# A change to a kernel

A Trainium2 kernel in raw Bass. Each change is traced through the code before it is run; then its result is given, and at the end why.

## The inputs

From the reference program:

~~~python
D_MODEL = 1024
BATCH = 1
SEQ = 512
DEPTH = 2
CHUNK = 64
Q_BLOCK = 128
ROPE_THETA = 10000.0
EPS = 1e-6
NEG_INF = -1e30
A_HEADS = 8
A_KV_HEADS = 2
A_HEAD_DIM = 64
A_WINDOW = 128
A_WIN_CHUNKS = A_WINDOW // CHUNK
MLA_HEADS = 8
MLA_Q_RANK = 256
MLA_KV_RANK = 128
MLA_NOPE = 64
MLA_ROPE = 32
MLA_V = 64
FOX_HEADS = 8
FOX_HEAD_DIM = 64
N_BRANCH = 3
BRANCH_WIDTH = 512
P_HEADS = 8
P_NKEYS = 128
P_EXPERTS = P_NKEYS * P_NKEYS
P_DKEY = 128
P_HALF = P_DKEY // 2
P_TOPK = 16
P_TOKEN_BLOCK = 128
IN_SIZES = (A_HEADS * A_HEAD_DIM, A_KV_HEADS * A_HEAD_DIM, A_KV_HEADS * A_HEAD_DIM,
            MLA_Q_RANK, MLA_KV_RANK, MLA_ROPE,
            FOX_HEADS * FOX_HEAD_DIM, FOX_HEADS * FOX_HEAD_DIM, FOX_HEADS * FOX_HEAD_DIM, FOX_HEADS,
            N_BRANCH * D_MODEL)
IN_COLS = sum(IN_SIZES)
kernel_name = "hybrid_chunk_causal_swa_mla_fox_peer"
~~~

The reference program's inputs, by name, type and shape:

~~~text
x: float32 [1, 512, 1024]
c: float32 [1, 1024]
w_ada: float32 [2, 1024, 6144]
b_ada: float32 [2, 6144]
norm1_g: float32 [2, 1024]
norm2_g: float32 [2, 1024]
w_in: float32 [2, 1024, 5800]
b_gate: float32 [2, 3072]
b_forget: float32 [2, 8]
swa_sink: float32 [2, 8]
swa_qnorm: float32 [2, 64]
swa_knorm: float32 [2, 64]
mla_q_norm: float32 [2, 256]
mla_w_q_up: float32 [2, 256, 768]
mla_kv_norm: float32 [2, 128]
mla_w_kv_up: float32 [2, 128, 1024]
mla_qnorm: float32 [2, 96]
mla_knorm: float32 [2, 96]
fox_qnorm: float32 [2, 64]
fox_knorm: float32 [2, 64]
w_branch: float32 [2, 3, 512, 1024]
w_out: float32 [2, 1024, 1024]
peer_w_q: float32 [2, 1024, 1024]
peer_sub_keys: float32 [2, 2, 128, 64]
peer_u: float32 [2, 16384, 1024]
peer_v: float32 [2, 16384, 1024]
~~~

## The kernel

This version passes the check below. Parts that the changes do not touch are left out, as marked.

~~~python
from contextlib import ExitStack
import numpy as np
import concourse.bass as bass
from concourse import mybir
F32 = mybir.dt.float32
F32R = mybir.dt.float32r
BF16 = mybir.dt.bfloat16
U32 = mybir.dt.uint32
ALU = mybir.AluOpType
ACT = mybir.ActivationFunctionType
AX = mybir.AxisListType
ds = bass.ds
LAYERS = 2
D = 1024
T = 512
KT = D // 128
TT = T // 128
# ... lines 18 to 25 left out
TOKENS = 32
SPARSE = 128
DENSE = T - SPARSE
# ... lines 29 to 33 left out
COLUMNS = {"query": 6, "select": 12, "route": 24, "rest": 8}
# ... lines 35 to 93 left out
    def __init__(self, sem, per_step, credit=8):
        self.sem = sem
# ... lines 96 to 102 left out
    def at(self, stage, layer, step, n):
        return layer * self.per_layer + step * self.per_step.get(stage, 0) + (self.base[stage] + n)
# ... lines 105 to 107 left out
    def begin(self, stage, layer, step, start=0):
# ... lines 109 to 120 left out
    def end(self, without=0):
# ... lines 122 to 125 left out
VECTOR_LINKS = {"ada": 1, "norm1": 1, "swa_kv": 4, "swa": 27, "mla_c": 6, "mla": 12, "fox": 8, "gates": 4, "norm2": 1,
                "query": 82, "select": 51}
PREPARE_LINKS = {"swa": 2, "mla": 4, "fox": 0}
SCALAR_LINKS = {"norm1": 1, "mla_c": 2, "norm2": 1}
def build_trunk(nc, x_t, stream, vecs, consts, c_t, gate_tiles, z_dram, tab_u, tab_v, u_rows, v_rows, out_t, route_dram, act_dram, layers=LAYERS):
    stages = PHASES
    ctx = ExitStack()
    with ctx:
        def sb(name, shape, dt=F32):
            return ctx.enter_context(nc.sbuf_tensor(name, shape, dt))
        def sem(name):
            return ctx.enter_context(nc.semaphore(name))
        signals = []
        def signal(name, per_step, credit=8):
            signals.append(Signal(sem(name), per_step, credit))
            return signals[-1]
        C = sb("C", [128, CONST_COLS])
        V = sb("V", [128, VEC_COLS])
        ident16 = sb("ident16", [128, 128], BF16)
        masks16 = sb("masks16", [128, 512], BF16)
        xT = sb("xT", [128, KT, T])
        W = sb("W", [128, SLOTS, 1024])
        modT = sb("modT", [128, 6 * KT])
        gain = sb("gain", [128, 2 * KT])
        spare = sb("spare", [128, 4, 16])
        gq = sb("gq", [128, 3])
        ident_r = sb("ident_r", [128, 128], F32R)
# ... lines 153 to 155 left out
        arena = mixer_memory.enter_context(nc.sbuf_tensor("arena", [128, ARENA], F32))
        gate_raw = mixer_memory.enter_context(nc.sbuf_tensor("gate_raw", [128, STEP_GATES, 1024], F32))
        z_in = gate_raw[:].rearrange("p a n -> p (a n)").rearrange("p (g t) -> p g t", t=T)
        at = [0]
# ... lines 160 to 177 left out
        v_cur = carve(T, [TT, 128])
# ... lines 179 to 197 left out
        shared = 2 * 4 * 1024 + 2 * DENSE
        at[0] = shared
        q_peer = carve(2 * T, [2, T])
        sval_cur = carve(2 * TT * 2 * 16, [2, TT, 2, 16])
        sidx_cur = carve(2 * TT * 2 * 16, [2, TT, 2, 16], U32)
        rest = carve(8 * 128, [8, 128])
        sval = carve(TT * HEADS * 32, [TT, HEADS, 2, 16])
        sidx = carve(TT * HEADS * 32, [TT, HEADS, 2, 16])
# ... lines 206 to 212 left out
        at[0] = shared
        route = [carve(128 * TOKENS, [128, TOKENS]) for _ in range(2)]
        cand = carve(HEADS * 256, [HEADS, 256])
        onehot16 = carve(HEADS * 256, [HEADS * 16, 16])
        pickT = carve(3 * DENSE, [3, DENSE])
        oh_i = cand.rearrange("p h (b i) -> p (h b) i", i=128).rearrange("p (b t) i -> p b t i", t=4)
        oh_g = onehot16.rearrange("p n c -> p (n c)").rearrange("p (b t i) -> p b t i", b=4, t=4)
# ... lines 220 to 224 left out
        assert at[0] <= ARENA, at[0]
        mixer_memory.close()
        h_lo = sb("h_lo", [128, KT, T], F32R)
        h_parts = [sb("h_hi", [128, KT, T], F32R), h_lo]
        u_parts = [sb("u_hi", [128, 4, 1024], F32R), sb("u_lo", [128, 4, 1024], F32R)]
        act_out = sb("act_out", [128, 2, DENSE])
        a_parts = [sb("a_hi", [128, 4, DENSE], F32R), sb("a_lo", [128, 4, DENSE], F32R)]
        act_in = sb("act_in", [128, 2, 4, DENSE])
        g_cur = sb("g_cur", [128, 2, DENSE // TOKENS, 4 * TOKENS])
# ... lines 234 to 239 stand in the diff
        PS += [ctx.enter_context(nc.psum_tensor(f"bank{i}", [128, 512], F32)) for i in (6, 7)]
        P0, S0, T0, O0, NS = PS[0:2], PS[2:4], PS[4:6], PS[6], PS[7]
        def cst(name):
            a, w = CONST[name]
            return C[:, a:a + w]
        def vec(name):
            a, w = VEC[name]
            return V[:, a:a + w]
# ... lines 248 to 258 left out
        held = sem("held")
# ... lines 260 to 296 left out
        per_column = {n: len(TILES[n][1]) for n in COLUMNS}
# ... lines 298 to 303 left out
        act_stored = [Signal(sem(f"act_stored{b}"), {n: 8 * w for n, w in COLUMNS.items()}, credit=16) for b in range(2)]
        key_scores = signal("key_scores", {"query": 2})
        key_scores_read = signal("key_scores_read", {"query": 2})
        pick_shifted = signal("pick_shifted", {"select": 1})
        pick_exp = signal("pick_exp", {"select": 1})
        picks_ready = signal("picks_ready", {"select": 3})
        picks_turned = signal("picks_turned", {"picked": 1})
        picks_copied = signal("picks_copied", {"picked": 1})
        Q = DENSE // 2 // 4
        QUADS = {}
        first = 0
        for n in range(COLUMNS["route"]):
            width = 0 if n >= 22 else 3 if n % 5 == 4 else 2
# ... lines 317 to 323 stand in the diff
        route_copied = signal("route_copied", {"route": Q})
        route_stored = [Signal(sem(f"route_stored{b}"), {"route": 48}, credit=16) for b in range(2)]
        h_hi_done = sem("h_hi_done")
        h_lo_done = sem("h_lo_done")
        act_loaded = [signal(f"act_loaded{b}", {"down": 16}, credit=0) for b in range(2)]
        g_loaded = [signal(f"g_loaded{b}", {"down": 16}, credit=0) for b in range(2)]
        weighted = signal("weighted", {"down": DOWN})
        a_hi_done = signal("a_hi_done", {"down": DOWN})
        a_lo_done = signal("a_lo_done", {"down": DOWN})
# ... lines 333 to 345 left out
        vector_chain = signal("vector_chain", VECTOR_LINKS)
# ... lines 347 to 349 left out
        def enter(eng, stage, layer):
            eng.wait_ge(boundary, (layer * nstage + stages.index(stage)) * 4 + 1)
# ... lines 352 to 372 left out
        def norms(stage):
            if stage == "swa_kv":
                return [([0], 128, 64, [vec("swa_k")], [k_cur[:, 0, :]], cst("block64"), "a")]
            if stage == "swa":
                return [([0], 128, 64, [gq[:, 0:1]], [q_next["swa"][:, 0, :]], cst("block64"), "a")]
            if stage == "mla_c":
                return [([0, 1], 128, 256, [vec("cq")[:, 0:1], vec("cq")[:, 1:2]],
                         [c_lat[:, 0, :], c_lat[:, 1, :]], cst("ones"), None),
                        ([2], 128, 128, [vec("ckv")], [c_lat[:, 2, :]], cst("ones"), None)]
            if stage == "mla":
                return [([2 * e + k], 96, 96, [(gq[:, 1:2], vec("mla_k"))[k]],
                         [(q_next, k_next)[k]["mla"][:, e, :]], cst("ones"), "b")
                        for e in range(2) for k in range(2)]
            return [([k], 128, 64, [(gq[:, 2:3], vec("fox_k"))[k]], [(q_next, k_next)[k]["fox"][:, 0, :]],
                     cst("block64"), None) for k in range(2)]
# ... lines 388 to 395 left out
        def column(stage, step, n):
            return step * COLUMNS[stage] + (FIRST_COLUMN[stage] + n - (QUERY_TILES if stage == "query" else 0))
# ... lines 398 to 409 left out
        def _(sp):
# ... lines 411 to 415 left out
            with sp.Fori(0, layers) as layer:
# ... lines 417 to 420 left out
                for stage in [s for s in STAGES if s in TILES and s not in EXPERT_STAGES]:
# ... lines 422 to 432 left out
                    with sp.Fori(0, steps) as step:
                        for n, slot in enumerate(slots):
                            if stage == "gates" and n < 2:
                                sp.wait_ge(gate_open.sem, gate_open.at("gates", layer, step, 3 * n + 3 - 6))
                                sp.dma_start(z_in[:, 3 * n:3 * n + 3, :].rearrange("p g t -> p (g t)"),
                                             z_dram[:, ds(step * (6 * T) + n * (3 * T), 3 * T)]).then_inc(z_loaded[n].sem, 16)
# ... lines 439 to 446 left out
                sp.wait_ge(tile_used.sem, layer * tile_used.per_layer + (max(tenant.values()) + 1))
                sp.sem_inc(held, 1)
                for stage in COLUMNS:
# ... lines 450 to 458 left out
                def load_down(step, first=False):
                    for n, slot in enumerate(TILES["down"][1]):
                        h = n // 4
                        if n % 4 == 0:
                            sp.wait_ge(a_lo_done.sem, a_lo_done.at("down", layer, step, n + 4 - DOWN))
                            sp.dma_start(act_in[:, h].rearrange("p n t -> p (n t)"),
                                         act_dram[:, ds(step * (DOWN * DENSE) + n * DENSE, 4 * DENSE)]
                                         ).then_inc(act_loaded[h].sem, 16)
                            sp.dma_start(g_cur[:, h], route_dram[:, :, ds(step * (DOWN * TOKENS) + n * TOKENS, 4 * TOKENS)]
                                         ).then_inc(g_loaded[h].sem, 16)
                        if first and n < 4:
                            sp.wait_ge(col_lo.sem, col_lo.at("rest", layer, 0, COLUMNS["rest"] + n + 1 - 4))
# ... lines 471 to 473 left out
                for b in range(2):
                    sp.wait_ge(route_stored[b].sem, route_stored[b].at("route", layer, STEPS["route"] - 1, 48))
# ... lines 476 to 489 left out
        def _(pe):
# ... lines 491 to 536 left out
            def values(stage, layer, step, n, w, act, off, pitch, kts, src=0):
                bank = proj_bank(stage, layer, step, n)
                for t in range(TT):
                    for k in range(kts):
                        last = mm(bank[:, t * 128:(t + 1) * 128], act[:, src + k, t * 128:(t + 1) * 128],
                                  w[:, k * pitch + off:k * pitch + off + 128], start=(k == 0), stop=(k == kts - 1))
                last.then_inc(tile_used.sem, 1)
# ... lines 544 to 621 left out
            def prepare(stage, layer, step, source=None):
# ... lines 623 to 636 left out
                if stage == "mla":
                    w = tile("mla", layer, step, 0)[0]
                    def up(n):
# ... lines 640 to 646 left out
                        else:
                            mm(bank[0:64, :], w[:, 384 + 64 * e:448 + 64 * e], c_lat[:, 2, :], start=True, stop=True)
                            mm(bank[64:96, :], cst("ident")[64:96, 64:96], k_rot[64:96, :],
                               start=True, stop=True, skip_group_check=True).then_inc(proj_ready.sem, 1)
                    return [(0, do(up, 0)), (1, do(up, 1)), (2, sums_of(0)), (2, sums_of(1)),
                            (3, rotate(0)), (3, rotate(1)), (4, do(up, 2)), (4, do(up, 3)),
                            (5, sums_of(2)), (5, sums_of(3)), (6, rotate(2)), (6, rotate(3)),
                            (7, do(values, "mla", layer, step, 4, w, c_lat, 512, 0, 1, src=2))]
                def up(n):
# ... lines 656 to 658 left out
                    else:
                        values("fox", layer, step, 2, w, hT, 0, 128, KT)
# ... lines 661 to 671 left out
            with pe.Fori(0, layers) as layer:
# ... lines 673 to 680 left out
                if "swa_kv" in stages:
# ... lines 682 to 685 left out
                    values("swa_kv", layer, 0, 1, w, hT, 0, 128, KT)
# ... lines 687 to 707 left out
                if "gates" in stages:
                    enter(pe, "gates", layer)
                    with pe.Fori(0, 4) as step:
                        for g in range(6):
# ... lines 712 to 715 left out
                            last = project(PS[2 + g % 2][:], wb[:, (g % 2) * 512:(g % 2) * 512 + 512], oT[i], kts=4)
                            last.then_inc((branch_ready if g % 2 == 0 else tile_used).sem, 1)
                    leave(pe)
                if "w_out" in stages:
                    enter(pe, "w_out", layer)
                    with pe.Fori(0, 2) as step:
                        for n in range(4):
                            w = load_wait("w_out", layer, step, n)
                            pe.wait_ge(mixed.sem, earlier(mixed, "w_out", layer, step, n, 4))
                            project(PS[n][:], w, mixT).then_inc(tile_used.sem, 1)
# ... lines 726 to 728 left out
                if "experts" in stages:
                    enter(pe, "experts", layer)
                    def product(stage, step, n, first=False, quad=None):
# ... lines 732 to 734 left out
                        if quad is not None and QUADS[n]:
                            beside = dict(zip((3, 7) if len(QUADS[n]) == 2 else (2, 5, 7), [[q] for q in QUADS[n]]))
                        t0, width = (0, T) if is_query(stage, n) else (SPARSE, DENSE)
                        for k in range(KT):
# ... lines 739 to 741 left out
                            last = product3(PS[6 + n % 2][:, 0:width],
# ... lines 743 to 748 left out
                    def score_keys(step, e):
                        pe.wait_ge(col_read.sem, col_read.at("query", layer, step, e + 1))
                        pe.wait_ge(key_scores_read.sem, key_scores_read.at("query", layer, step, e - 1))
                        for c in range(2):
                            for t in range(TT):
                                last = mm(PS[2 + 2 * e + c][:, t * 128:(t + 1) * 128],
# ... lines 755 to 757 left out
                    def turn_picks(step):
                        pe.wait_ge(picks_ready.sem, picks_ready.at("select", layer, step, 3))
                        pe.wait_ge(picks_copied.sem, picks_copied.at("picked", layer, step - 1, 0))
                        for n in range(3):
                            last = nc.tensor.transpose(PS[2][:, n * 128:(n + 1) * 128], pick[:, n, :], cst("ident"))
# ... lines 763 to 771 left out
                    def select(step, former=None):
                        for n in range(12):
                            product("select", step, n)
# ... lines 775 to 782 left out
                                          start=(p == 0), stop=(p == 1))
                        last.then_inc(h_turned, 1)
                    for n in range(12):
                        product("select", 0, n)
                        if n == 5:
                            turn_h()
                    select(1)
                    with pe.Fori(2, TT) as step:
                        select(step, step - 1)
# ... lines 792 to 797 stand in the diff
                                      start=True, stop=True)
                        last.then_inc(route_product.sem, 1)
                    turn_picks(TT - 1)
                    with pe.Fori(0, STEPS["route"]) as step:
                        for n in range(COLUMNS["route"]):
                            product("route", step, n, quad=quad)
                    for n in range(COLUMNS["rest"]):
                        product("rest", 0, n)
                    def outputs(step, first=False, last_step=False):
                        for j in range(DOWN):
# ... lines 808 to 810 left out
                            for i, bank in enumerate(DENSE_BANKS):
                                t0, d0 = i // 2 * 128, i % 2 * 512
                                if opens and i == 0:
                                    pe.wait_ge(route_copied.sem, route_copied.at("route", layer, STEPS["route"] - 1, Q))
# ... lines 815 to 818 left out
                                last = product3(PS[bank][:], [a[:, j % 4, t0:t0 + 128] for a in a_parts],
# ... lines 820 to 829 left out
                    for k in range(KT):
                        last = nc.tensor.transpose(pair[:, k * 128:(k + 1) * 128],
                                                   gathered_rows[:, 0, k * 128:(k + 1) * 128], cst("ident"))
                    last.then_inc(sparse_turned, 1)
                    for i, bank in enumerate(DENSE_BANKS):
                        pe.wait_ge(y_copied, layer * 6 + (i + 1))
                        pe.sem_inc(held, 1)
                        for c in range(4):
                            d0 = i % 2 * 512 + c * 128
                            last = nc.tensor.transpose(PS[bank][:, c * 128:(c + 1) * 128],
                                                       gathered_rows[:, 1 + i // 2, d0:d0 + 128], cst("ident"))
# ... lines 841 to 843 left out
        def _(act):
            chain = Chain(act, scalar_chain)
            fn = nc.scalar.activation
            def stream_norm(stage, layer):
                enter(act, stage, layer)
                chain.begin(stage, layer, 0)
                for k in range(KT):
                    if k >= 2:
                        act.wait_ge(square_sums.sem, square_sums.at(stage, layer, 0, k - 1))
                    fn(sq[:, k % 2, :], xT[:, k, :], ACT.Square).then_inc(squares.sem, 1)
                act.wait_ge(square_sums.sem, square_sums.at(stage, layer, 0, KT))
                chain.link(fn(lnv[:, 0, :], NS[:], ACT.Ln, bias=cst("eps"), scale=1.0 / D))
                fn(rstd[:, 0, :], lnv[:, 0, :], ACT.Exp, scale=-0.5).then_inc(stream_rstd.sem, 1)
                b = 0 if stage == "norm1" else 3 * KT
                for k in range(KT):
                    act.wait_ge(stream_scaled.sem, stream_scaled.at(stage, layer, 0, k + 1))
                    fn(hT[:, k, :], hT[:, k, :], ACT.Identity, bias=modT[:, b + k:b + k + 1])
                chain.end()
                leave(act)
            def square(stage, layer, step, n, parts, slot):
                proj_wait(act, stage, layer, step, n)
                fn(sq[0:parts, slot % 2, :], P0[n % 2][0:parts, :], ACT.Square).then_inc(proj_squared.sem, 1)
# ... lines 866 to 870 left out
            def log_mean(stage, layer, step, u):
                tiles_, parts, width, _, _, _, rot = norms(stage)[u]
                act.wait_ge(proj_sums.sem, proj_sums.at(stage, layer, step, u + 1))
                fn(lnv[0:parts, u % 2, :], NS[0:parts, :], ACT.Ln, bias=cst("eps")[0:parts, :], scale=1.0 / width
                   ).then_inc(sums_read.sem, 1)
            def inverse_rms(stage, layer, step, u):
# ... lines 877 to 880 left out
                fn(rstd[0:parts, u % 2, :], lnv[0:parts, u % 2, :], ACT.Exp, scale=-0.5).then_inc(proj_rstd.sem, 1)
# ... lines 882 to 889 left out
            def attention(stage, layer, step, beside=()):
                units = [(e, i) for e in range(2) for i in range(TT)]
                def expo(u):
# ... lines 893 to 896 left out
                    if stage == "swa":
                        fn(stat[:, 16 + u:17 + u], sinks[:, e:e + 1], ACT.Exp, bias=nm)
                    fn(probs[:, u % 2, 0:width], S0[u % 2][:, 0:width], ACT.Exp, bias=nm,
                       accum_out=stat[:, 8 + u:9 + u]).then_inc(probs_ready.sem, 1)
                def copy(u):
# ... lines 902 to 905 left out
                    fn(probsT[:, u % 2, 0:width], T0[u % 2][:, 0:width], ACT.Copy).then_inc(turned_copied.sem, 1)
                def keep_gates(after):
                    for i in gates_after(stage, after):
                        act.wait_ge(gate_done.sem, gate_done.at(stage, layer, step, i + 1))
                        act.wait_ge(z_stored[i].sem, z_stored[i].at(stage, layer, step, 0))
                        fn(mixT[:, i, :], GATE_BANK[stage][:], ACT.Copy).then_inc(z_copied.sem, 1)
# ... lines 912 to 934 left out
            fn(ident16[:], cst("ident"), ACT.Copy).then_inc(setup_done, 1)
            fn(masks16[:], C[:, CONST["mask_own_chunks"][0]:CONST["mask_own_chunks"][0] + 512], ACT.Copy
               ).then_inc(setup_done, 1)
            fn(ident_r[:], cst("ident"), ACT.Copy).then_inc(setup_done, 1)
            act.wait_ge(x_loaded, 16)
            with act.Fori(0, layers) as layer:
                if "ada" in stages:
                    enter(act, "ada", layer)
                    act.wait_ge(vecs_loaded, layer * 32 + 32)
                    fn(c_silu, c_rows, ACT.Sigmoid).then_inc(cond_sigmoid, 1)
# ... lines 945 to 947 left out
                for stage in ("swa_kv", "swa", "mla_c", "mla", "fox"):
# ... lines 949 to 953 left out
                    else:
# ... lines 955 to 959 left out
                        if stage == "mla_c":
                            act.wait_ge(vector_chain.sem, vector_chain.at(stage, layer, 0, 2))
                            chain.link(fn(fgt[0:8, 2, :], fgt[0:8, 1, :], ACT.Exp, scale=-1.0))
                            chain.link(fn(fgt[0:8, 2, :], fgt[0:8, 2, :], ACT.Ln, bias=cst("one")[0:8, :]))
# ... lines 964 to 966 left out
                if "gates" in stages:
                    enter(act, "gates", layer)
                    with act.Fori(0, 4) as step:
                        act.wait_ge(bias_copied.sem, bias_copied.at("gates", layer, step, 1))
                        for g in range(6):
# ... lines 972 to 974 left out
                            fn(sig[:, g % 2, :], z_in[:, g, :], ACT.Sigmoid, bias=gate_b[:, g:g + 1]).then_inc(gate_open.sem, 1)
# ... lines 976 to 981 left out
                if "experts" in stages:
                    enter(act, "experts", layer)
                    for k in range(KT):
                        fn(h_parts[0][:, k, :], hT[:, k, :], ACT.Copy).then_inc(h_hi_done, 1)
                    def lead(stage, step, n):
# ... lines 987 to 989 left out
                        fn(u_parts[0][:, u_buffer(stage, n), :], raw, ACT.Copy).then_inc(col_hi.sem, 1)
                    def read_query(step, n):
                        act.wait_ge(col_done.sem, col_done.at("query", layer, step, n + 1))
                        act.wait_ge(key_scores.sem, key_scores.at("query", layer, step, n - 1))
                        fn(q_peer[:, n, :], PS[6 + n % 2][:], ACT.Copy).then_inc(col_read.sem, 1)
                    def read_column(stage, step, n):
# ... lines 996 to 998 left out
                        fn(act_out[:, n % 2, :], PS[6 + n % 2][:, 0:DENSE], ACT.Gelu).then_inc(col_read.sem, 1)
                        act.wait_ge(col_read.sem, col_read.at(stage, layer, step, n + 1))
                        act.dma_start(act_dram[:, ds(column(stage, step, n) * DENSE, DENSE)], act_out[:, n % 2, :]
                                      ).then_inc(act_stored[n % 2].sem, 16)
                    def exponentials(step):
                        act.wait_ge(pick_shifted.sem, pick_shifted.at("select", layer, step, 1))
                        t2 = top.rearrange("p h k -> p (h k)")
                        fn(t2, t2, ACT.Exp).then_inc(pick_exp.sem, 1)
# ... lines 1007 to 1022 left out
                    columns("select", 0)
                    with act.Fori(1, TT) as step:
                        columns("select", step, former=step - 1)
                    def copy_routes(step, n):
                        for q in QUADS[n]:
                            group = q // 8
                            b = group % 2
                            act.wait_ge(route_product.sem, route_product.at("route", layer, step, q + 1))
                            if q % 8 == 0:
                                act.wait_ge(route_stored[b].sem, route_stored[b].at("route", layer, step, 16 * (group // 2)))
                            t0 = q % 8 * 4
                            fn(route[b][:, :, t0:t0 + 4], PS[q % 3][:].rearrange("p (t j) -> p j t", t=4), ACT.Copy
                               ).then_inc(route_copied.sem, 1)
                            if q % 8 == 7:
                                act.wait_ge(route_copied.sem, route_copied.at("route", layer, step, q + 1))
# ... lines 1038 to 1050 stand in the diff
                            act.wait_ge(row_used.sem, row_used.at("late", layer, 0, 8))
                            act.sem_inc(held, 1)
                            fn(dots, dots, ACT.Gelu).then_inc(sparse_gelu, 1)
                        read_column("rest", 0, n - 2)
                    def lead_down(step, j):
                        raw, loaded, value = tile("down", layer, step, j)
                        act.wait_ge(loaded, value)
                        act.wait_ge(col_done.sem, col_done.at("down", layer, step, j - 3))
                        fn(u_parts[0][:, j % 4, :], raw, ACT.Copy).then_inc(col_hi.sem, 1)
                    def round_weighted(step, j):
                        act.wait_ge(weighted.sem, weighted.at("down", layer, step, j + 1))
                        act.wait_ge(col_done.sem, col_done.at("down", layer, step, j - 3))
                        fn(a_parts[0][:, j % 4, :], act_in[:, j // 4, j % 4, :], ACT.Copy).then_inc(a_hi_done.sem, 1)
# ... lines 1064 to 1066 left out
                    for b in range(2):
                        act.wait_ge(route_stored[b].sem, route_stored[b].at("route", layer, STEPS["route"] - 1, 48))
# ... lines 1069 to 1081 left out
                    for i, bank in enumerate(DENSE_BANKS):
# ... lines 1083 to 1087 left out
                        fn(gathered_rows[:, 1 + i // 2, i % 2 * 512:i % 2 * 512 + 512], PS[bank][:], ACT.Copy
# ... lines 1089 to 1094 left out
        def _(pool):
# ... lines 1096 to 1099 left out
            with pool.Fori(0, layers) as layer:
                for stage in stages:
# ... lines 1102 to 1105 left out
                    def pass_gates(where, step, first, more):
                        for i in range(STEP_GATES):
# ... lines 1108 to 1113 left out
                            nc.gpsimd.dma_start(z_dram[:, ds((step * STEP_GATES + (first + i)) * T, T)], mixT[:, i, :]
# ... lines 1115 to 1125 left out
                    if stage == "experts":
# ... lines 1127 to 1143 left out
                        for n in range(12):
                            lower("select", 0, n)
                        pool.wait_ge(rows_ready, (layer + 1) * 2)
                        pool.sem_inc(held, 1)
                        for step in range(1, TT):
                            for n in range(12):
                                lower("select", step, n)
# ... lines 1151 to 1153 left out
                        for c in range(2 * COLUMNS["route"] + COLUMNS["rest"]):
                            if c < 2 * COLUMNS["route"]:
                                lower("route", c // COLUMNS["route"], c % COLUMNS["route"])
                            else:
                                lower("rest", 0, c - 2 * COLUMNS["route"])
# ... lines 1159 to 1169 left out
        def _(dve):
            chain = Chain(dve, vector_chain)
            chain.held = held
            stt, tt, ts = nc.vector.scalar_tensor_tensor, nc.vector.tensor_tensor, nc.vector.tensor_scalar
            def modulation(stage, layer, step, n, m):
# ... lines 1175 to 1177 left out
                stt(mod_product, w, 1.0, c_silu, ALU.mult, ALU.mult, accum_out=mod_sum[:, m:m + 1]
                    ).then_inc(mod_summed.sem, 1)
            def add_bias(stage, layer, step, first):
                dve.wait_ge(mod_summed.sem, mod_summed.at(stage, layer, step, KT))
                chunk = ds((step + first) * KT, KT)
                chain.link(tt(modT[:, chunk], mod_sum, V[:, chunk], ALU.add))
            def stream_norm(stage, layer):
# ... lines 1185 to 1189 left out
                chain.link(stt(g, sc, 1.0, vec("norm1" if n1 else "norm2"), ALU.add, ALU.mult))
                dve.wait_ge(stream_rstd.sem, stream_rstd.at(stage, layer, 0, 1))
                for k in range(KT):
                    stt(hT[:, k, :], xT[:, k, :], g[:, k:k + 1], rstd[:, 0, :], ALU.mult, ALU.mult
# ... lines 1194 to 1251 left out
            def attention(stage, layer, step, o, beside=()):
                units = [(e, i) for e in range(2) for i in range(TT)]
                def maxi(u):
# ... lines 1255 to 1258 left out
                    if stage == "swa":
                        chain.link(nc.vector.tensor_reduce(nm, S0[u % 2][:, 0:width], AX.X, ALU.max))
                        ts(nm, nm, sinks[:, e:e + 1], -1.0, ALU.max, ALU.mult).then_inc(max_ready.sem, 1)
# ... lines 1262 to 1264 left out
                def scale(u):
# ... lines 1266 to 1291 left out
                nc.vector.tensor_copy(o[:, ds(step, 1), :].rearrange("p a t -> p (a t)"), O0[:]
# ... lines 1293 to 1313 left out
            with dve.Fori(0, layers) as layer:
                if "ada" in stages:
                    enter(dve, "ada", layer)
                    dve.wait_ge(cond_sigmoid, layer + 1)
                    tt(c_silu, c_rows, c_silu, ALU.mult).then_inc(cond_ready, 1)
# ... lines 1319 to 1329 left out
                for stage in ("swa_kv", "swa", "mla_c", "mla", "fox"):
# ... lines 1331 to 1335 left out
                    else:
                        step = 0
                        chain.begin(stage, layer, step)
                        if stage == "swa_kv":
                            for n, (name, dim) in enumerate((("swa_q", 64), ("mla_q", 96), ("fox_q", 64))):
                                chain.mark(ts(gq[:, n:n + 1], vec(name), float(dim) ** -0.5, None, ALU.mult))
                            norm(stage, layer, step, 0)
                            copy_values(stage, layer, step, 1)
                        if stage == "mla_c":
                            norm(stage, layer, step, 0)
                            proj_wait(dve, stage, layer, step, 4)
                            chain.link(ts(fgt[0:8, 0, :], T0[0][0:8, :], vec("b_forget")[0:8, :], None, ALU.add))
                            chain.mark(stt(fgt[0:8, 1, :], fgt[0:8, 0, :], -1.0, fgt[0:8, 0, :], ALU.mult, ALU.max))
# ... lines 1349 to 1353 left out
                            chain.link(nc.vector.tensor_tensor_scan(cst("fq")[0:8, :], cst("fk")[0:8, :], fgt[0:8, 3, :],
                                                                    0.0, ALU.mult, ALU.add))
                            chain.mark(ts(cst("fk")[32:40, :], cst("fq")[0:8, :], -1.0, None, ALU.mult))
                            chain.mark(nc.vector.tensor_copy(cst("fq")[64:72, :], cst("fq")[0:8, :]))
                            ts(cst("fk")[96:104, :], cst("fq")[0:8, :], -1.0, None, ALU.mult).then_inc(proj_drained.sem, 1)
                        chain.end()
                    leave(dve)
                if "gates" in stages:
                    enter(dve, "gates", layer)
                    with dve.Fori(0, 4) as step:
                        chain.begin("gates", layer, step)
                        nc.vector.tensor_copy(gate_b[:, 0:6], V[:, ds(VEC["b_gate"][0] + step * 6, 6)]
                                              ).then_inc(bias_copied.sem, 1)
                        for g in range(6):
# ... lines 1368 to 1373 left out
                            tt(gated[:, g % 2, :], sig[:, g % 2, :], PS[2 + g % 2][:], ALU.mult).then_inc(branch_gated.sem, 1)
                            dve.wait_ge(branch_gated.sem, branch_gated.at("gates", layer, step, g + 1))
                            y = mixT[:, ds(2 * step + e, 1), :].rearrange("p a t -> p (a t)")
# ... lines 1377 to 1382 left out
                if "w_out" in stages:
                    enter(dve, "w_out", layer)
                    with dve.Fori(0, 2) as step:
                        for n in range(4):
                            dve.wait_ge(tile_used.sem, tile_used.at("w_out", layer, step, n + 1))
                            xk = xT[:, ds(step * 4 + n, 1), :].rearrange("p a t -> p (a t)")
                            stt(xk, PS[n][:], modT[:, ds(2 * KT + step * 4 + n, 1)], xk, ALU.mult, ALU.add
# ... lines 1390 to 1393 left out
                if "experts" in stages:
# ... lines 1395 to 1399 left out
                    with dve.Fori(0, 4) as step:
                        chain.begin("query", layer, step)
                        for e in range(2):
                            cells = [(t, c) for t in range(TT) for c in range(2)]
                            def cell(t, c):
                                return PS[2 + 2 * e + c][:, t * 128:(t + 1) * 128], sval_cur[:, e, t, c, :], sidx_cur[:, e, t, c, :]
# ... lines 1406 to 1424 left out
                            sv = sval.rearrange("p t h c k -> p t h (c k)")[:, :, ds(2 * step + e, 1), :]
                            si = sidx.rearrange("p t h c k -> p t h (c k)")[:, :, ds(2 * step + e, 1), :]
                            chain.mark(nc.vector.tensor_copy(sv.rearrange("p t h n -> p t (h n)"),
                                                             sval_cur[:, e].rearrange("p t c k -> p t (c k)")))
                            nc.vector.tensor_copy(si.rearrange("p t h n -> p t (h n)"),
                                                  sidx_cur[:, e].rearrange("p t c k -> p t (c k)")
                                                  ).then_inc(key_scores_read.sem, 1)
                            dve.wait_ge(key_scores_read.sem, key_scores_read.at("query", layer, step, e + 1))
                            chain.settle_for_search()
                        chain.end()
# ... lines 1435 to 1440 stand in the diff
                    def row_wait(k):
                        where, at_step, i = gather_place(k)
                        landed = row_gathered[k % GATHERS]
                        dve.wait_ge(landed.sem, landed.at(where, layer, at_step, 16 * (i // GATHERS + 1)))
                    def sparse_up(k):
                        row_wait(k)
                        stt(gather_slot(k), gather_slot(k), 1.0, pair[:], ALU.mult, ALU.mult, accum_out=dots[:, k:k + 1]
                            ).then_inc(row_used.sem, 1)
                    def select(step, former=None, sparse=()):
                        chain.begin("select", layer, step)
                        sv = sval[:, ds(step, 1)].rearrange("p a h c k -> p (a h) c k")
                        si = sidx[:, ds(step, 1)].rearrange("p a h c k -> p (a h) c k")
# ... lines 1453 to 1474 left out
                        chain.mark(ts(pos_part[:, 0, :], p2, 4, None, ALU.logical_shift_right))
                        chain.link(ts(pos_part[:, 1, :], p2, 15, None, ALU.bitwise_and))
                        chain.link(nc.vector.tensor_copy(pos_f.rearrange("p a n -> p (a n)"),
                                                         pos_part.rearrange("p a n -> p (a n)")))
                        for half in range(2):
                            chain.link(tt(onehot16, pos_f[:, half, :].unsqueeze(2).broadcast_to([128, 128, 16]),
                                          cst("iota")[:, 0:16].unsqueeze(1).broadcast_to([128, 128, 16]), ALU.is_equal))
                            o4 = onehot16.rearrange("p (h k) c -> p h k c", h=HEADS)
                            chain.link(tt(o4, o4, si[:, :, half, :].unsqueeze(2).broadcast_to([128, HEADS, 16, 16]),
                                          ALU.mult))
                            if half == 0 and former is not None:
                                copy_picks(former)
                            nc.vector.tensor_reduce(pick[:, half, :], onehot16, AX.X, ALU.add).then_inc(picks_ready.sem, 1)
                            dve.wait_ge(picks_ready.sem, picks_ready.at("select", layer, step, half + 1))
                        if not isinstance(step, int):
                            pass
                        elif step == 0:
                            stt(row_f, pick[:, 0, :], float(KEYS), pick[:, 1, :], ALU.mult, ALU.add).then_inc(rows_ready, 1)
                            dve.wait_ge(rows_ready, layer * 2 + 1)
                            dve.sem_inc(held, 1)
                            ts(row, row_f, vec("row_base"), None, ALU.add).then_inc(rows_ready, 1)
                        for k in sparse:
                            sparse_up(k)
                        dve.wait_ge(pick_exp.sem, pick_exp.at("select", layer, step, 1))
                        chain.link(nc.vector.tensor_reduce(esum[:, 0, :], top, AX.X, ALU.add))
                        chain.link(nc.vector.reciprocal(esum[:, 1, :], esum[:, 0, :]))
                        tt(pick[:, 2, :].rearrange("p (h k) -> p h k", h=HEADS), top,
                           esum[:, 1, :].unsqueeze(2).broadcast_to([128, HEADS, 16]), ALU.mult).then_inc(picks_ready.sem, 1)
                        chain.end()
                    select(0)
                    dve.wait_ge(picks_ready.sem, picks_ready.at("select", layer, 0, 3))
# ... lines 1506 to 1509 left out
                    for step in range(1, TT):
                        select(step, step - 1 if step > 1 else None, range(8 * (step - 1), 8 * step))
                    dve.wait_ge(iota_placed, layer + 1)
                    dve.sem_inc(held, 1)
                    for step in range(2):
                        for q in range(Q):
                            if step == 0 and q == 2:
                                copy_picks(TT - 1)
                                dve.wait_ge(picks_copied.sem, picks_copied.at("picked", layer, 2, 1))
                                dve.sem_inc(held, 1)
                            elif step == 0 and q == 0:
                                dve.wait_ge(picks_copied.sem, picks_copied.at("picked", layer, 1, 1))
                                dve.sem_inc(held, 1)
                            dve.wait_ge(route_product.sem, route_product.at("route", layer, step, q - 3))
                            four = step * (DENSE // 2) + 4 * q
# ... lines 1525 to 1531 stand in the diff
                            sparse_up(24 + Q * step + q)
                    for k in range(24 + 2 * Q, SPARSE):
                        sparse_up(k)
                    dve.wait_ge(row_used.sem, row_used.at("late", layer, 0, 8))
                    dve.sem_inc(held, 1)
                    nc.vector.memset(pair[:], 0.0).then_inc(sparse_weights, 1)
                    dve.wait_ge(sparse_gelu, layer + 1)
                    dve.sem_inc(held, 1)
                    tt(weight, dots, share, ALU.mult).then_inc(sparse_weights, 1)
                    dve.wait_ge(sparse_weights, (layer + 1) * 3)
                    dve.sem_inc(held, 1)
                    def sparse_down(step, j):
# ... lines 1544 to 1546 left out
                        stt(pair[:], gather_slot(j), weight[:, ds(step * 8 + j, 1)], pair[:], ALU.mult, ALU.add
                            ).then_inc(row_used.sem, 1)
                    def weigh(step, j):
# ... lines 1550 to 1554 left out
                        tt(a3, a3, g_cur[:, h, :, (j % 4) * TOKENS:(j % 4 + 1) * TOKENS], ALU.mult).then_inc(weighted.sem, 1)
# ... lines 1556 to 1577 left out
                    def add_output(k, t0, y):
                        x = xT[:, k, t0:t0 + 128]
                        stt(x, y, modT[:, 5 * KT + k:5 * KT + k + 1], x, ALU.mult, ALU.add)
# ... lines 1581 to 1584 left out
                    for i, bank in enumerate(DENSE_BANKS):
                        dve.wait_ge(y_turned, layer * 6 + (i + 1))
                        dve.sem_inc(held, 1)
                        for c in range(4):
                            add_output(i % 2 * 4 + c, SPARSE + i // 2 * 128, PS[bank][:, c * 128:(c + 1) * 128])
                    leave(dve)
    assert not MISCOUNTED, MISCOUNTED
def lay_constants():
# ... lines 1593 to 1626 left out
    put("iota", np.tile(np.arange(128), (128, 1)))
# ... lines 1628 to 1733 left out
def build(nc, arrays, **options):
# ... lines 1735 to 1737 left out
    route = nc.dram_tensor("route_scratch", (128, DENSE // TOKENS, 128 * TOKENS), F32, kind="Internal").ap()
# ... lines 1739 to 1742 left out
~~~

## The check

Each version is built for the chip and then run in the instruction-level simulator with its race detector on. The run must end, and the outputs must be finite and agree with the reference within bounds. A version can fail by a data race, a semaphore race, a deadlock, NaN or inf, wrong values, a read of memory that it has not written, or a refusal by the build. The simulator fills memory that was never written with NaN and refuses most reads of bytes that still belong to an earlier tile. The race detector takes semaphore waits and drains, with what follows from them, as order. Queue order serves between TensorE's matmuls and transposes, except in the row-tile case below; on another engine it does not order a compute instruction's write after an earlier compute instruction's read, whatever the distance. It also counts as data races, when nothing orders them, two engines on one PSUM bank and 32-partition quadrant, reads included; two matmuls from different row tiles of one tiling mode into one bank and quadrant; and two Pool instructions in which different Q7 cores both read or both write the same 16 partitions, the cores being counted from each operand's start partition. A wait on an engine's compute instruction covers its earlier compute instructions. Most reads of SBUF or PSUM bytes last written under another tensor's name are refused, padding included.

## Change 1, to the kernel above

~~~diff
--- before.py
+++ after.py
@@ -234,6 +234,7 @@
         assert shared + 16 * DENSE <= shared + 2 * 128 * TOKENS + 2 * HEADS * 256
         sb("selection", [128, ARENA - shared - (4 * 2 + 8 + 8) * DENSE])
         gathered_rows = sb("gathered_rows", [128, 6, D])
+        minus_share = sb("minus_share", [128, DENSE])
         PS = [ctx.enter_context(nc.psum_tensor(f"bank{i}", [128, 512], F32)) for i in range(4)]
         pair = ctx.enter_context(nc.psum_tensor("banks4and5", [128, 1024], F32))
         PS += [pair[:, 0:512], pair[:, 512:1024]]
@@ -317,7 +318,10 @@
             QUADS[n] = list(range(first, first + width))
             first += width
         assert first == Q, first
+        HALVED = [quads[i] for quads in QUADS.values() for i in range(len(quads)) if i < 2]
         iota_placed = sem("iota_placed")
+        distances = signal("distances", {"route": 2 * len(HALVED)})
+        onehots_a = signal("onehots_a", {"route": len(HALVED)})
         onehots_i = signal("onehots_i", {"route": Q})
         onehots_g = signal("onehots_g", {"route": Q})
         route_product = signal("route_product", {"route": Q})
@@ -792,6 +796,8 @@
                     def quad(step, q):
                         pe.wait_ge(onehots_i.sem, onehots_i.at("route", layer, step, q + 1))
                         pe.wait_ge(onehots_g.sem, onehots_g.at("route", layer, step, q + 1))
+                        if q in HALVED:
+                            pe.wait_ge(onehots_a.sem, onehots_a.at("route", layer, step, HALVED.index(q) + 1))
                         pe.wait_ge(route_copied.sem, route_copied.at("route", layer, step, q - 2))
                         for t in range(4):
                             last = mm(PS[q % 3][:, t * 128:(t + 1) * 128], oh_i[:, q % 4, t, :], oh_g[:, q % 4, t, :],
@@ -1038,13 +1044,32 @@
                                 act.dma_start(route_dram[:, ds(step * 6 + group, 1), :].rearrange("p a n -> p (a n)"),
                                               route[b].rearrange("p j t -> p (j t)")
                                               ).then_inc(route_stored[b].sem, 16)
+                    def weighted_onehots(step, q):
+                        nth = HALVED.index(q)
+                        act.wait_ge(route_product.sem, route_product.at("route", layer, step, q - 3))
+                        four = step * (DENSE // 2) + 4 * q
+                        for t in range(2, 4):
+                            fn(oh_g[:, q % 4, t, :], cst("iota"), ACT.Abs, bias=pickT[:, 1, ds(four + t, 1)], scale=-1.0
+                               ).then_inc(distances.sem, 1)
+                        for t in range(2, 4):
+                            act.wait_ge(distances.sem, distances.at("route", layer, step, 2 * nth + t - 1))
+                            last = fn(oh_g[:, q % 4, t, :], oh_g[:, q % 4, t, :], ACT.Relu,
+                                      bias=pickT[:, 2, ds(four + t, 1)], scale=minus_share[:, ds(four + t, 1)])
+                        last.then_inc(onehots_a.sem, 1)
                     exponentials(TT - 1)
+                    act.wait_ge(picks_copied.sem, picks_copied.at("picked", layer, 1, 1))
+                    act.sem_inc(held, 1)
                     with act.Fori(0, STEPS["route"]) as step:
                         for n in range(COLUMNS["route"]):
+                            if n == COLUMNS["route"] - 2:
+                                act.wait_ge(picks_copied.sem, picks_copied.at("picked", layer, 2, 1))
+                                act.sem_inc(held, 1)
                             lead("route", step, n)
                             if n >= 2:
                                 copy_routes(step, n - 2)
                             read_column("route", step, n - 2)
+                            for q in QUADS[n][:2]:
+                                weighted_onehots(step, q)
                     for n in range(COLUMNS["rest"]):
                         lead("rest", 0, n)
                         if n == 4:
@@ -1435,6 +1460,7 @@
                     nc.vector.tensor_copy(PS[3][:, 0:128], cst("iota")).then_inc(iota_placed, 1)
                     def copy_picks(step):
                         dve.wait_ge(picks_turned.sem, picks_turned.at("picked", layer, step - 1, 1))
+                        ts(minus_share[:, ds((step - 1) * 128, 128)], PS[2][:, 256:384], -1.0, None, ALU.mult)
                         nc.vector.tensor_copy(pickT[:, :, ds((step - 1) * 128, 128)],
                                               PS[2][:, 0:384].rearrange("p (n t) -> p n t", n=3)
                                               ).then_inc(picks_copied.sem, 1)
@@ -1525,7 +1551,7 @@
                             iota = PS[3][:, 0:128]
                             tt(oh_i[:, q % 4], pickT[:, 0, four:four + 4].unsqueeze(2).broadcast_to([128, 4, 128]),
                                iota.unsqueeze(1).broadcast_to([128, 4, 128]), ALU.is_equal).then_inc(onehots_i.sem, 1)
-                            for t in range(4):
+                            for t in range(2 if q in HALVED else 4):
                                 last = ts(oh_g[:, q % 4, t, :], iota, pickT[:, 1, four + t:four + t + 1],
                                           pickT[:, 2, four + t:four + t + 1], ALU.is_equal, ALU.mult)
                             last.then_inc(onehots_g.sem, 1)
~~~

### Trace

1. The hunks, in order.
 - A new SBUF tensor `minus_share`, [128, 384] fp32 (1536 bytes per partition), allocated after `gathered_rows`.
 - `HALVED` holds the first two quads of each column. New signals are `distances` and `onehots_a`.
 - PE `quad` gains a wait on `onehots_a`.
 - Activation gains `weighted_onehots`, which writes `oh_g[:, q % 4, 2:4, :]`, and two waits on `picks_copied`.
 - `copy_picks` gains a Vector `ts` that reads `PS[2][:, 256:384]` and writes `minus_share`.
 - For halved quads, Vector writes only t = 0, 1 of `oh_g`.

2. Counts. Q = 384/2/4 = 48. Columns 4, 9, 14 and 19 hold three quads, the other 18 of the first 22 hold two, and columns 22 and 23 hold none: 36 + 12 = 48. `HALVED` has 22 × 2 = 44 entries, so `distances` takes 88 per step and `onehots_a` takes 44. Each call gives two Abs increments and one increment on the last Relu. The wait `2 * nth + t - 1` gives 1 and 2 for nth = 0 and 87 and 88 for nth = 43. The totals agree.

3. Arithmetic. Abs gives d = |pick − iota|. Relu gives max(0, share − share·d). At d = 0 that is share. At d = 1 the single-rounding multiply-add gives exactly 0, and beyond that the value is negative and clamped. `PS[2][:, 256:384]` is the turned `pick[:, 2]`, the same data as `pickT[:, 2]`. The values are right.

4. Is `minus_share` written before it is read? `copy_picks(1)` and `copy_picks(2)` fill columns 0 to 255. Step 0 on Activation uses columns up to 4·47+3 = 191, after `picks_copied.at("picked", layer, 1, 1)`. Step 1 reads 192 to 383, after the wait at n = 22 for `(2, 1)`. The `ts` stands before the incrementing `tensor_copy` on the same engine, so that wait covers it. Closed.

5. Could the second `picks_copied` wait hang? `copy_picks(TT - 1)` runs on Vector at step 0, q == 2, after PE's `turn_picks(TT - 1)`, long before column 22. The first wait needs `copy_picks(2)` inside Vector's `select(3)`, placed before its `pick_exp` wait. Activation has by then issued `exponentials(TT - 1)` anyway. No cycle is printed.

6. Deadlock among quads. Column 5 has [11, 12]. Activation for q = 12 waits for `route_product` 9, the product of quad 8 in PE column 4. Quad 8 needs quad 5 copied (Activation column 4) and its own `onehots_a` (Activation column 4), both earlier. Column 6 has [13, 14], needing quads 9 and 10; these need copies of 6 and 7, issued in Activation column 5. Step 1, column 0: q = 0 waits for 48 − 3 = 45, quad 44 in column 20. These cases progress. The last pair, 46 and 47, waits on quads 42 and 43 of column 19, which is also earlier.

7. Steady-state reuse of `oh_g`. Slot q % 4 is written after `route_product` reaches q − 3, which means quad q − 4 has been multiplied. Vector and Activation write disjoint t. PE waits for both. For q = 10, not halved, Vector writes all four t after its own wait. Closed for q ≥ 4.

8. The first trip is different. `oh_g` is not fresh memory: it is `onehot16` rearranged, 8·256 = 2048 floats, exactly 4·4·128. Vector's `select(3)` still uses `onehot16`. Which wait keeps Activation's first writes after that use? For q = 0 in step 0, `route_product.at("route", layer, 0, -3)` asks only for counts already met before this layer's first quad.

9. The other candidate is `picks_copied.at("picked", layer, 1, 1)`, met by `copy_picks(2)`. In `select(3, former=2)` that call stands under `if half == 0 and former is not None: copy_picks(former)`. It comes before `nc.vector.tensor_reduce(pick[:, half, :], onehot16, ...)` for half 0, and before half 1's `is_equal` write, multiply and reduce on `onehot16`. The semaphore therefore reports a point in the middle of Vector's use of the buffer.

10. Does `exponentials(TT - 1)` help? It waits for `pick_shifted` of step 3. The printed `select` waits for `pick_exp` only after both halves, so Activation may run ahead of the one-hot work.

11. Does the column work order it? At n = 0 Activation does `lead("route", 0, 0)` and `read_column("route", 0, -2)`, which is select column 10; at n = 1, column 11. PE finishes those products before `turn_picks(TT - 1)`, whose wait on `picks_ready.at("select", layer, step, 3)` is the point that follows Vector's `select(3)`. Only `read_column("route", 0, 0)`, at n = 2, needs a PE product after it. Quads 0 to 3 are written at n = 0 and 1, so slots 0 to 3, t = 2, 3, half of `onehot16`, are exposed. Pool's gather waits in the left-out lines could order some of this through `row_used`; they are not shown and are not guessed.

12. Concretely, slot 0, t = 2 is floats 256 to 383 of `onehot16`, entries n = 16 to 23. Vector may still write half 1's comparison there or reduce it while Activation writes distances. Either order also risks wrong picks.

13. Operands. Activation reads `cst("iota")` in SBUF, so bank 3 is not shared. Bias and scale are [128, 1] pointers, which the Trainium skill's ScalarE page allows. Their offset depends on the loop register; the skill does not say whether that form builds. In the gates stage the bias goes through `gate_b` first, which leaves some doubt but proves nothing.

14. `PS[2]` gets a second Vector read before `picks_copied`. PE's next write there, quad 2, waits for `onehots_i` 3, which Vector issues after the copy. No conflict arises. The total SBUF space cannot be formed from the printed lines; growth is 1.5 KiB.

15. Weighing: counts, values and progress hold. The lasting finding is Activation's unordered write to `oh_g` for quads 0 to 3 over Vector's live `onehot16` in `select(3)`. The race detector would be expected to report it first. A build refusal of the register-held pointers, or a hidden Pool ordering, remains the smaller possibility.

Verdict before the run: it fails with a data race (chance of passing: 14 in 100).

### Result

The version failed with a data race.

~~~text
RaceCondition: Single-core race (core 0)
WRITE(arena) without proper synchronization with prior op READ(arena) which is DVE instruction #1229, but this WRITE is only synchronized with DVE instructions through #1225.
Prior Instruction I-17469 : DVE TensorReduce wait:S[vector_chain]>=R[DVE_tmp_17466] out=[dt.float32@arena_set+14464:[[23040, 128], [1, 128]]] in=[dt.float32@arena_set+19200:[[23040, 128], [16, 128], [1, 16]]] op=AluOpType.add axis=AxisListType.X  update:S[picks_ready]++1
Current Instruction I-9145 : ACT Activation out=[dt.float32@arena_set+19456:[[23040, 128], [1, 128]]] in=[dt.float32@C_set+3200:[[4363, 128], [1, 128]], dt.float32@arena_set:R[Activation_tmp_9143][[23040, 128], [1, 1]], -1, 0] func=ActivationFunctionType.Abs  update:S[distances]++1
Prior Instruction Traceback:
  File 
~~~

## Trying a fix

Steps 8, 9 and 11 found this fault: `oh_g[:, 0, 2, :]` starts at 19456, 256 floats past `onehot16` at 19200. Activation is ordered only through DVE #1225, while DVE #1229, likely half 1's `tensor_reduce`, still reads. A wait for `select(3)`'s second `picks_ready` is missing.

~~~diff
--- before.py
+++ after.py
@@ -1058,4 +1058,5 @@
                         last.then_inc(onehots_a.sem, 1)
                     exponentials(TT - 1)
+                    act.wait_ge(picks_ready.sem, picks_ready.at("select", layer, TT - 1, 2))
                     act.wait_ge(picks_copied.sem, picks_copied.at("picked", layer, 1, 1))
                     act.sem_inc(held, 1)
~~~

The second `picks_ready` of `select(3)` comes from the last reader of `onehot16`, so every Activation write to `oh_g` follows it. It comes before `sparse_up` and the `pick_exp` wait, so it adds no wait on them, and Vector's later increments follow the counted ones. No count or space changes. Left are a circular wait through left-out Pool gathers, now that Activation waits for recent quads, or a second race that the first one hid; both look less likely than a pass. Chance of passing: 83 in 100.

The patched version passed the check.

The pass bears out the diagnosis: with the added wait no second race, circular wait or build refusal appears. The message itself names only slot 0, t = 2; slots 1 to 3 follow from the code. The patched version was not run on a chip. It cures the fault and keeps the whole change. It gives up Activation's overlap of its first `lead` and `read_column` with the end of `select(3)`'s one-hot work, though it is the `weighted_onehots` calls for quads 0 to 3 that need that order. The forecast's risk from Pool gathers guessed at left-out lines.

## Why change 1 failed

The deciding rule is the check's: it takes semaphore waits as order, so a wait orders a write only after what precedes the counted increment. In the passing kernel Vector alone wrote `oh_g`, after waiting for both reduces of `select(3)`. The Trainium skill's architecture page says engines run in parallel and unsynchronised access to the same memory is a real hazard, so a chip could pick wrong experts or lose one-hots, depending on timing (not run).

The trace in hindsight. The trace's forecast was right. Step 9 decided it, with step 12 placing floats 256 to 383 exactly where the message writes.

Step 11 is false in "Only `read_column("route", 0, 0)`, at n = 2, needs a PE product after it": `copy_routes(step, 0)` runs before it at n = 2 and waits for `route_product` 1. Step 12's "Either order also risks wrong picks" is too broad: distances that land between half 0's reduce and half 1's comparison are overwritten, which spoils nothing in the picks. Step 14's "PE's next write there, quad 2" holds only for `copy_picks(3)`; after copies 1 and 2 it is `turn_picks`, which waits on `picks_copied`.

Step 11's Pool doubt rested on left-out lines; the failing run shows no such order. Step 13's doubt over register-held pointers and step 14's over SBUF space are settled by the patched version, which keeps both and passes.

To carry over. When part of a write moves to another engine and the target shares memory with an earlier stage's scratch, check that some wait before the write, directly or through another engine, orders it after the last use of that scratch. A wait counted by a copy in the middle of that use is not enough.
